# A change to a kernel

A Trainium2 kernel in raw Bass. Each change is traced through the code before it is run; then its result is given, and at the end why.

## The inputs

From the reference program:

~~~python
D_MODEL = 1024
BATCH = 1
SEQ = 512
DEPTH = 1
HEAD_DIM = 64
ROPE_THETA = 10000.0
RMS_EPS = 1e-6
NEG_INF = -1e30
Q_BLOCK = 64
A_HEADS = 8
IDX_HEADS = 8
IDX_DIM = 32
DSA_TOPK_MAX = 256
B_HEADS = 8
B_KV_HEADS = 2
B_GROUP = B_HEADS // B_KV_HEADS
CMP_LEN = 32
CMP_STRIDE = 16
CMP_HIDDEN = 128
SLC_LEN = 64
SLC_TOPN = 16
WINDOW = 512
N_GROUPS = 4
EXPERTS_PER_GROUP = 8
N_EXPERTS = N_GROUPS * EXPERTS_PER_GROUP
TOP_K_INNER = 2
D_EXPERT = 256
MOE_BLOCK = 256
IN_SPLITS = (A_HEADS * HEAD_DIM, HEAD_DIM, HEAD_DIM, IDX_HEADS * IDX_DIM, IDX_DIM, IDX_HEADS,
             B_HEADS * HEAD_DIM, 6 * B_KV_HEADS * HEAD_DIM, 3 * B_HEADS, D_MODEL, D_MODEL)
IN_WIDTH = sum(IN_SPLITS)
SPLIT_POINTS = tuple(int(v) for v in np.cumsum(IN_SPLITS)[:-1])
N_HEADS = 8
QK_NOPE_DIM = 128
QK_ROPE_DIM = 64
V_HEAD_DIM = 128
Q_LORA_RANK = 3 * D_MODEL // 8
KV_LORA_RANK = D_MODEL // 4
Q_BLOCK_2 = 128
CONV_CHANNELS = D_MODEL
CONV_WIDTH = 31
D_FF = 4 * D_MODEL
N_BRANCHES = 2
def setup_inputs(seed=0):
    out = dict(first_inputs(seed))
    for name, value in second_inputs(seed + 1).items():
        if name != "x":
            out[name + "_2"] = value
    for name, value in third_inputs(seed + 2).items():
        if name != "x":
            out[name + "_3"] = value
    return out
def setup_inputs(seed=0):
    import zlib
    import numpy as np
    out = dict(_drawn_inputs(seed))
    spreads = {}
    factors = {'b_group': 8.0, 'fox_bf_3': 4.84}
    for name, (base, spread) in spreads.items():
        noise = np.random.default_rng([zlib.crc32(name.encode()), seed]).standard_normal(out[name].shape)
        drawn = base * np.exp(spread * noise) if base else spread * noise
        out[name] = jnp.asarray(drawn.astype(out[name].dtype))
    for name, factor in factors.items():
        out[name] = (out[name] * factor).astype(out[name].dtype)
    return out
~~~

## The kernel

This version passes the check below. Parts that the changes do not touch are left out, as marked.

~~~python
from collections import deque
from contextlib import ExitStack
import numpy as np
import concourse.bass as bass
from concourse import mybir
ALU = mybir.AluOpType
ACT = mybir.ActivationFunctionType
F32 = mybir.dt.float32
F32R = mybir.dt.float32r
U32 = mybir.dt.uint32
I32 = mybir.dt.int32
AX = mybir.AxisListType.X
P = 128
# ... lines 14 to 73 left out
class Signal:
    def __init__(self, sem):
        self.sem, self.n, self.at = sem, 0, {}
    def __call__(self, key):
        return self.sem, self.at.get(key, 0)
# ... lines 79 to 87 left out
class Lane:
    def __init__(self, engine, own, ends, name):
        self.go, self.own, self.ends, self.name = engine, own, ends, name
        self.passed, self.last, self.tile = {}, None, 0
    def wait_ge(self, sem, val):
        if val and self.passed.get(sem, 0) < val:
            self.passed[sem] = val
            self.go.wait_ge(sem, val)
    def inc(self, signal, key=None, by=1):
        signal.n += by
        if key is not None:
            assert signal.at.get(key, signal.n) == signal.n, key
            signal.at[key] = signal.n
        self.last = (signal.sem, signal.n)
        return signal.sem, by
    def end(self, stage):
        self.ends[stage, self.name] = self.last
    def ended(self, stage, name):
        return self.ends.get((stage, name)) or (self.own.sem, 0)
class Slab:
    def __init__(self, slot, pieces, before):
        self.slot, self.pieces, self.before, self.freed, self.also = slot, pieces, before, None, []
# ... lines 110 to 114 left out
def build(nc, a, out):
    with ExitStack() as ctx:
# ... lines 117 to 124 left out
        KB = 1024
# ... lines 126 to 162 left out
        mm, tp = signal("s_mm"), signal("s_tp")
        ev, hi, own_a = signal("s_ev"), signal("s_hi"), signal("s_act")
        dv, lo, own_v = signal("s_dv"), signal("s_lo"), signal("s_dve")
# ... lines 166 to 182 left out
        def vcol(name, k):
            return vec[:, VCOL[name] + k:VCOL[name] + k + 1]
# ... lines 185 to 203 left out
        tiles, in_pair, next_pair, low_on_pool = [], {}, [0], set()
# ... lines 205 to 219 left out
        def act_hi(e, upto):
            while e.tile <= min(upto, e.tile_end):
                t = e.tile
                e.wait_ge(*landed(tiles[t][0]))
                if tiles[t][4] is not None:
                    e.wait_ge(*mm(("tile", tiles[t][4])))
                A_(e).activation(pair_of(t)[0], tiles[t][1], ACT.Copy).then_inc(*e.inc(hi, ("hi", t)))
                e.tile += 1
        def dve_lo(e, upto):
            while e.tile <= min(upto, e.tile_end):
                t = e.tile
                if t in low_on_pool:
                    e.tile += 1
                    continue
                e.wait_ge(*hi(("hi", t)))
                p = pair_of(t)
                e.go.tensor_tensor(p[1], tiles[t][1], p[0].bitcast(F32), ALU.subtract).then_inc(*e.inc(lo, ("lo", t)))
                e.tile += 1
# ... lines 238 to 250 left out
        def products(e, bank, pairs, key):
            n = len(pairs)
            for j, (lt, rt) in enumerate(pairs):
                i = e.go.matmul(bank, lt, rt, start=j == 0, stop=j == n - 1)
            i.then_inc(*e.inc(mm, key))
# ... lines 256 to 265 left out
        def turns(e, items, key):
# ... lines 267 to 269 left out
            i.then_inc(*e.inc(tp, key))
# ... lines 271 to 278 left out
            e.go.tensor_tensor(N.acc[:], N.acc[:], N.square(k)[:], ALU.add).then_inc(*e.inc(dv, (N.tag, "add", k)))
# ... lines 280 to 604 left out
        class Turns:
# ... lines 606 to 623 left out
            def take(self, e, key, dst, src):
                e.wait_ge(*tp(key))
# ... lines 626 to 798 left out
        def att1_act(e):
            e.tile_end = gate_t[15]
            e.wait_ge(*dv(("roped", len(turned_) - 1)))
            for t in range(LAST):
                if t < NU:
# ... lines 804 to 807 left out
                    e.wait_ge(*tp(("t", t - 4, 1 if t >= 4 and units1[t - 4][0] == "c" else 0)))
# ... lines 809 to 830 left out
        def att1_dve(e):
            e.tile_end = gate_t[15]
            side = side0 = sel = None
            for t in range(LAST):
                if t < NU:
# ... lines 836 to 839 left out
                    if kind == "c":
                        e.wait_ge(*tp(("t", t - 4, 0)))
# ... lines 842 to 899 left out
                if t in fin_at:
# ... lines 901 to 912 left out
                    if br in (0, 3) and i >= 2:
                        e.wait_ge(*tp(("turn", i - 2, br == 3)))
# ... lines 915 to 922 left out
        class Merge:
            def __init__(self, tag, gate, gcol, yw, src, high, low, done, free, dst, add, rot, bias=None, lead=0):
# ... lines 925 to 934 left out
                for what, m in self.order:
                    sw_, v = held[m // 4][what == "wy"]
                    tile(sw_, v[:, :, P * (m % 4):P * (m % 4) + P], 8)
                    mine = self.wy if what == "wy" else self.tiles
# ... lines 939 to 941 left out
        def merge_pe(e, M, src, then=None, banks=None, begun=0):
# ... lines 943 to 958 left out
        def merge_act(e, M, ready=None, then=None):
            for n, (what, m) in enumerate(M.order):
# ... lines 961 to 968 left out
                if what == "gate":
                    e.wait_ge(*mm(("tile", M.tiles[m])))
# ... lines 971 to 977 left out
        def merge_dve(e, M, then=None, between=None):
# ... lines 979 to 1025 left out
        for j in range(16):
# ... lines 1027 to 1029 left out
            yE_t.append(len(tiles) - 1)
# ... lines 1031 to 1036 left out
        E_END = len(tiles)
        def mixE_act(e):
            e.tile_end = E_END - 1
            act_hi(e, yE_t[1])
            for w_ in range(2):
                e.wait_ge(*tp(("turn", NT - 1, w_ == 0)))
# ... lines 1043 to 1055 left out
            for j in range(16):
                e.wait_ge(*mm(("tile", yE_t[j])))
                act_hi(e, yE_t[j] + 2)
# ... lines 1059 to 1063 left out
            for m in range(8):
                act_hi(e, oE[m] + 2)
                e.wait_ge(*dv(("xE", m)))
# ... lines 1067 to 1069 left out
        def grown(e, k):
            e.go.activation(h[:, k, :], x[:, k, :], ACT.Copy, scale=vcol("norm_ffn", k)).then_inc(*e.inc(ev, ("h2", k)))
        def mixE_dve(e):
            e.tile_end = E_END - 1
            for w_ in range(2):
                e.wait_ge(*tp(("turn", NT - 1, w_ == 1)))
# ... lines 1076 to 1079 left out
            dve_lo(e, yE_t[1])
# ... lines 1081 to 1085 left out
            for m in range(8):
# ... lines 1087 to 1089 left out
                e.go.tensor_scalar(lw[:, m, :], lw[:, m, :], vcol("norm_ffn", m), None, ALU.mult).then_inc(*e.inc(dv, ("lw", m)))
                dve_lo(e, yE_t[2 * m] + 2)
                e.wait_ge(*mm(("tile", yE_t[2 * m])))
                e.wait_ge(*ev(("sgate", 8 + m)))
                e.go.tensor_tensor(merged1[:, m, :], ba, gates1[m], ALU.mult).then_inc(*e.inc(dv, ("yE", 2 * m)))
                dve_lo(e, yE_t[2 * m + 1] + 2)
                e.wait_ge(*mm(("tile", yE_t[2 * m + 1])))
                e.go.tensor_tensor(tm[m % 2][:], bb, gates1[8 + m], ALU.mult).then_inc(*e.inc(dv, ("yE", 2 * m + 1)))
# ... lines 1098 to 1102 left out
            for m in range(8):
                dve_lo(e, oE[m] + 2)
                e.wait_ge(*mm(("tile", oE[m])))
                e.go.tensor_tensor(x[:, m, :], x[:, m, :], ps[m % 3][:], ALU.add).then_inc(*e.inc(dv, ("xE", m)))
# ... lines 1107 to 1109 left out
        def mixE_pe(e):
# ... lines 1111 to 1114 left out
            for j in range(16):
                w_ = j % 2
                e.wait_ge(*dv(("yE", j - 6)))
# ... lines 1118 to 1124 stand in the diff
        def logits(e, k):
            e.wait_ge(*dv(("lw", k)))
            e.wait_ge(*dv(("xE", k)))
# ... lines 1128 to 1130 left out
        HALF, NMAIN, NB = 64, 16, 24
# ... lines 1132 to 1144 left out
        YO = 80 * KB + 4 * room.top
        yo_hi, yo_lo = at("yo_hi", YO, [P, 1024], F32R), at("yo_lo", YO + 4 * KB, [P, 1024], F32R)
# ... lines 1147 to 1150 left out
        onehot = [at(f"onehot{j}", 80 * KB + 4 * room.top + 2 * KB * j, [P, 512], F32R) for j in range(2)]
# ... lines 1152 to 1173 left out
        def tokens_sp(e):
            e.wait_ge(*dv(("yE", 15)))
# ... lines 1176 to 1210 left out
        def route_act(e):
# ... lines 1212 to 1218 left out
            for i in range(NT):
                for c in range(2):
                    e.wait_ge(*tp(("row", i, c)))
# ... lines 1222 to 1236 left out
        def route_dve(e):
# ... lines 1238 to 1242 left out
            gm, gx, pg, v1, dd, x1, den, v2 = c4
# ... lines 1244 to 1246 left out
            e.wait_ge(*tp("lg"))
# ... lines 1248 to 1269 left out
            step(g.tensor_tensor(dd, v2, v1, ALU.subtract), "esub")
# ... lines 1271 to 1329 left out
        def to_tokens(e, bb):
# ... lines 1331 to 1333 left out
            e.wait_ge(*mm(("cb", bb - 2, 7)))
            e.go.scalar_tensor_tensor(out=onehot[bb % 2][:], in0=slot_of[1][:], scalar=slots_, in1=tabs[:, 2, :],
                                      op0=ALU.is_equal, op1=ALU.add).then_inc(*e.inc(dv, ("onehot", bb)))
            e.wait_ge(*e.last)
        def gather(e, bb):
            s = (in_xg if bb < NMAIN else in_xh)[bb % 2]
            e.wait_ge(*tp(("x", bb - 2, 1)))
# ... lines 1341 to 1348 left out
        moe_w = [[None, None] for _ in range(2 * NB)]
        moe_order = [(h_, 1) for h_ in range(RING)] + [(h_, 0) for h_ in range(RING)]
        moe_order += [(h_, q) for h_ in range(RING, 2 * NB) for q in range(2)]
        for h_, q in moe_order:
# ... lines 1353 to 1355 left out
            j = slab(sl, [(v, w_[h_] if h_ < 2 * NMAIN else w_)])
            slabs[j].freed = (mm, ("gu", h_ // 2)) if q == 0 else (mm, ("dn", h_ // 2, 1))
            if h_ < RING:
                slabs[j].also += [(mm, ("tile", E_END - 1))] if q == 0 else [(mm, ("tile", yE_t[15])), (dv, ("yE", 15))]
            moe_w[h_][q] = (j, v.rearrange("p (k n) -> p k n", n=1024 if q else 512))
        slabs[moe_w[4][0][0]].also += [(tp, ("row", NT - 1, 1))]
        M1 = len(slabs)
        def more_sp(e):
            for h_ in range(2 * NMAIN, 2 * NB):
                q = h_ - 2 * NMAIN
# ... lines 1366 to 1373 left out
            e.wait_ge(*mm(("gu", NB - 1)))
        BACK = [ps[j] for j in (0, 1, 3, 4, 5, 6, 7, 3)]
# ... lines 1376 to 1381 stand in the diff
                    h_ = slice(HALF * r, HALF * r + HALF)
                    i = e.go.matmul(bank[h_, :], rows[:, h_], weights[r], start=start, stop=stop)
                    if stop:
                        i.then_inc(*e.inc(mm, key if r else None))
            def turn_x(bb, before):
                e.wait_ge(*(in_xg if bb < NMAIN else in_xh)[bb % 2](("x", bb)))
                for c in range(2):
                    e.wait_ge(*dv(("xm", before, c)))
# ... lines 1390 to 1392 left out
            def down(bb):
# ... lines 1394 to 1396 left out
                for c in range(2):
                    e.wait_ge(*dv(("y", bb - 1, c)))
                    e.wait_ge(*dv(("xm", bb - 1, 5 + c)))
# ... lines 1400 to 1410 stand in the diff
                    e.wait_ge(*ev(("wrow", k)))
            turn_x(b0, b0 - 1)
            for bb in range(b0, b1):
# ... lines 1414 to 1418 left out
                for k in range(8):
                    two_products(e, ps[2], xgT[bb % 2][:, k, :], [moe_w[2 * bb + r][0][1][:, k, :] for r in range(2)],
# ... lines 1421 to 1434 stand in the diff
                    e.wait_ge(*tp(("x", bb, c)))
                    e.wait_ge(*mm(("gu", bb - 2)))
                    e.go.activation(xgT[bb % 2][:, 4 * c:4 * c + 4, :].rearrange("p a b -> p (a b)"), ps[c][:], ACT.Copy
                                    ).then_inc(*e.inc(ev, ("x", bb, c)))
            def high(bb):
                for c in range(2):
                    e.wait_ge(*mm(("dn", bb, c)))
                    e.wait_ge(*mm(("cb", bb - 1, 7)))
                    e.go.activation(yo_hi[:, 512 * c:512 * c + 512], ps[6 + c][:], ACT.Copy).then_inc(*e.inc(ev, ("y", bb, c)))
            turned_x(b0)
            for bb in range(b0, b1):
# ... lines 1446 to 1448 left out
                e.wait_ge(*tp(("g", bb)))
                e.go.activation(tm[bb % 2][:, 256:512], ps[2][:, 0:256], ACT.Copy).then_inc(*e.inc(ev, ("g", bb)))
                if bb + 1 < b1:
                    turned_x(bb + 1)
# ... lines 1453 to 1467 stand in the diff
                e.go.scalar_tensor_tensor(out=g[:, 0:256], in0=g[:, 0:256], scalar=wslot[:, bb % 2:bb % 2 + 1], in1=ps[2][:, 256:512],
                                          op0=ALU.mult, op1=ALU.mult).then_inc(*e.inc(dv, ("up", bb)))
            if b0:
                for bb in range(b0, b0 + 2):
                    place(e, bb)
            weights_of(e, b0)
            for bb in range(b0, b1):
                if bb + 2 < b1:
                    place(e, bb + 2)
# ... lines 1477 to 1483 stand in the diff
                low(bb)
                if bb == 1:
                    nf, g4 = (vec[:, VCOL[n_]:VCOL[n_] + 8] for n_ in ("norm_final", "norm_mix_pre_2"))
                    e.go.tensor_tensor(gain34, nf, g4, ALU.mult).then_inc(*e.inc(dv, "gain34"))
                if bb == 4:
                    e.wait_ge(*in_pos(2))
# ... lines 1490 to 1497 stand in the diff
            src = a["positions_2"]
            e.go.dma_start(posi2, bass.AP(tensor=src.tensor, offset=src.offset, ap=[[0, P], [1, 512]])
                           ).then_inc(*e.inc(in_pos, 2, 16))
# ... lines 1501 to 1514 stand in the diff
        hpV = (at("hpv_hi", YO + 8 * KB, [P, 8, 512], F32R), at("hpv_lo", 128 * KB, [P, 8, 512], F32R))
        squares = (at("sq3", 64 * KB, [P, 8, 512]), at("sq4", 112 * KB, [P, 8, 512]))
        r34, r3row = tm[5], tm[4]
        def extra_added(e):
            e.wait_ge(*dv(("xm", NB - 1, 7)))
        def back_act(e):
            def square(n, k0, k1):
                for k in range(k0, k1):
                    e.go.activation(squares[n][:, k, :], x[:, k, :], ACT.Square, scale=(1.0, vcol("norm_final", k))[n]
# ... lines 1524 to 1526 left out
            act_hi(e, qk_t[0])
            for k in range(8):
                e.wait_ge(*dv(("xm", NMAIN - 1, k)))
                e.go.activation(hpV[0][:, k, :], x[:, k, :], ACT.Copy, scale=gain34[:, k:k + 1]).then_inc(*e.inc(ev, ("hpV", k)))
            act_hi(e, qk_t[1])
            square(0, 0, 8)
            square(1, 0, 3)
            act_hi(e, qk_t[2])
            square(1, 3, 8)
            e.go.activation(col[:, 1:2], eps, ACT.Sqrt).then_inc(*e.inc(own_a))
            act_hi(e, qk_t[3])
# ... lines 1538 to 1540 left out
            act_hi(e, qk_t[4])
            e.wait_ge(*dv("mean4"))
            e.go.activation(r2, roots[1], ACT.Sqrt, bias=eps).then_inc(*e.inc(ev, "root4"))
        def back_dve(e):
# ... lines 1545 to 1554 left out
            dve_lo(e, qk_t[0])
# ... lines 1556 to 1559 left out
            dve_lo(e, qk_t[1])
            fold(0, n3.acc)
            dve_lo(e, qk_t[2])
            fold(1, n4.acc)
            dve_lo(e, qk_t[3])
# ... lines 1565 to 1578 left out
            dve_lo(e, qk_t[4])
# ... lines 1580 to 1591 left out
        MOE_END = mm, ("dn", NB - 1, 1)
# ... lines 1593 to 1614 left out
        for t in fill_t[6:]:
            low_on_pool.add(t)
            slabs[tiles[t][0]].freed = (pl, ("lo", t))
        K1 = len(slabs)
        for s in range(K0, K1):
            if slabs[s].before is None:
# ... lines 1621 to 1633 left out
        def p2_pe(e):
# ... lines 1635 to 1668 left out
            e.wait_ge(*ev("r3row"))
# ... lines 1670 to 1681 left out
        def p2_act(e):
# ... lines 1683 to 1693 left out
            e.go.activation(r3row[:], n3.bank[:], ACT.Copy).then_inc(*e.inc(ev, "r3row"))
# ... lines 1695 to 1703 left out
            act_hi(e, fill_t[2])
# ... lines 1705 to 1707 left out
        def fill_act(e, j):
# ... lines 1709 to 1714 left out
            act_hi(e, fill_t[j] + 2)
        def fill_dve(e, j):
# ... lines 1717 to 1720 left out
            dve_lo(e, fill_t[j] + 2)
# ... lines 1722 to 1733 left out
        def conv_dve(e, n):
            for _ in range(n):
# ... lines 1736 to 1739 left out
                if k == 0:
# ... lines 1741 to 1747 left out
                    i = e.go.tensor_scalar(b, u, cw[:, m, 0:1], vcol("conv_b_2", m), ALU.mult, ALU.add)
# ... lines 1749 to 1759 left out
        def scaled(e, N, dst, src, gain, tag):
            for k in range(N.K):
                e.go.scalar_tensor_tensor(out=dst[:, k, :], in0=src[:, k, :], scalar=vcol(gain, k), in1=N.bank[:], op0=ALU.mult,
# ... lines 1763 to 1767 left out
        def p2_dve(e):
# ... lines 1769 to 1771 left out
            def norm(k0, k1):
                for k in range(k0, k1):
                    e.wait_ge(*pl(("hpN", k - 2)))
                    e.go.scalar_tensor_tensor(out=hpn_u(k)[:], in0=x[:, k, :], scalar=gain34[:, k:k + 1], in1=r34[:],
                                              op0=ALU.mult, op1=ALU.mult).then_inc(*e.inc(dv, ("hpN", "u", k)))
            e.wait_ge(*ev("r34"))
            take(0)
            dve_lo(e, qk_t[5])
# ... lines 1780 to 1784 left out
            dve_lo(e, fill_t[0])
            take(4)
            e.wait_ge(*dv(("nq", "add", 2)))
            norm(0, 3)
            dve_fold(e, n_kv, 1)
            take(5)
            dve_lo(e, fill_t[1])
            norm(3, 6)
            dve_recip(e, n_q)
            norm(6, 8)
            dve_lo(e, fill_t[2])
# ... lines 1796 to 1806 left out
                                   ).then_inc(*e.inc(dv, "kr" if h_ else None))
            e.wait_ge(*dv("pad2"))
# ... lines 1809 to 1818 stand in the diff
        FILL2 = 34
        CONV2 = 7
        turns2 = Turns([("t2", t) for t in range(NU2)], lambda k: False, (2,))
# ... lines 1822 to 1846 left out
        def head2_pe(e, hh, part):
            w_, w = uq[hh // 4]
            if part == "qr":
# ... lines 1850 to 1854 left out
                products(e, ps[3][:], [(w[:, k, o:o + P], cq[:, k, :]) for k in range(3)], ("qr", hh))
            elif part == "qn":
                o = P * (hh % 4)
                e.wait_ge(*(ev(("vv", hh - 1)) if hh % 2 else ev(("qr", hh))))
                products(e, ps[3][:], [(w[:, k, o:o + P], cq[:, k, :]) for k in range(3)], ("qn", hh))
            elif part == "kn":
                e.wait_ge(*landed(s_kv))
                e.wait_ge(*ev(("qn", hh)))
                products(e, ps[3][:], [(kv_v[:, 0, k, P * hh:P * hh + P], ckv[:, k, :]) for k in range(2)], ("kn", hh))
# ... lines 1864 to 1900 left out
        def att2_pe(e):
# ... lines 1902 to 1913 left out
            for t in range(STEPS2):
                middle = (dealt(t - 1) + dealt(t) + 1) // 2
                ahead = units2[t][0] + 1 if t < NU2 and units2[t][0] < 7 else None
                if t < NU2:
# ... lines 1918 to 1923 left out
                    products(e, ps[t % 2][:, 0:n], [(qn[:, P * i:P * i + P], kn[:, 0:n]),
                                                       (roped_pair(hh)[:, P * i:P * i + P], kr[hh % 2][:, 0:n])],
                             ("s2", t))
                if ahead is not None and units2[t][1] in MIDWAY:
                    head2_pe(e, ahead, MIDWAY[units2[t][1]])
                fill_pe(e, middle)
                if t == NU2 + 1:
                    e.wait_ge(*ev(("e2", NU2 - 2)))
                    pe_tile(e, mN[0].tiles[0], ps[0][:], hpN)
                if 0 <= t - 2 < NU2:
# ... lines 1934 to 1940 left out
                    r.then_inc(*e.inc(tp, ("t2", t - 2)))
                if 0 <= t - 3 < NU2:
# ... lines 1943 to 1947 left out
                    products(e, ps[4][:, P * i:P * i + P], [(vv[:, P * j:P * j + P], p[:, P * j:P * j + P]) for j in range(i + 1)],
                             ("o2", t - 3))
                fill_pe(e, dealt(t))
                if ahead is not None and units2[t][1] in ENDING:
                    head2_pe(e, ahead, ENDING[units2[t][1]])
        def att2_act(e):
            for part in ("qr", "qn", "kn", "vv"):
                head2_act(e, 0, part)
            for t in range(STEPS2):
                ahead = units2[t][0] + 1 if t < NU2 and units2[t][0] < 7 else None
                if t < NU2:
# ... lines 1959 to 1961 left out
                    e.wait_ge(*tp(("t2", t - 4)))
                    e.go.activation(s[:, 0:n], ps[t % 2][:, 0:n], ACT.Exp, bias=m[:, 0:1], scale=-1.0, accum_out=m[:, 2:3]
                                    ).then_inc(*e.inc(ev, ("e2", t)))
# ... lines 1965 to 1970 stand in the diff
                    e.wait_ge(*mm(("o2", t - 3)))
                    e.go.activation(oT[:, hh, :], ps[4][:], ACT.Copy).then_inc(*e.inc(ev, ("oT", hh)))
                if ahead is not None and units2[t][1] in MIDWAY:
# ... lines 1974 to 1976 left out
                if ahead is not None and units2[t][1] in ENDING:
                    head2_act(e, ahead, ENDING[units2[t][1]])
# ... lines 1979 to 1984 stand in the diff
                    e.wait_ge(*dv(("rc2", t - 1)))
                    e.wait_ge(*tp(("t2", t - 3)))
                    e.go.tensor_scalar(dg[(t - 1) % 2], ident, sm[(t - 1) % 12][:, 3:4], None, ALU.mult).then_inc(*e.inc(pl, ("dg2", t - 1)))
                for j in fills_at(t):
                    if j + 2 < 16:
                        u = fill_t[j + 2]
                        e.wait_ge(*hi(("hi", u)))
                        p = pair_of(u)
# ... lines 1993 to 1998 stand in the diff
                    e.wait_ge(*ev(("e2", t - 1)))
                    e.go.reciprocal(m[:, 3:4], m[:, 2:3]).then_inc(*e.inc(dv, ("rc2", t - 1)))
                if t < NU2:
# ... lines 2002 to 2006 left out
                if t < NU2 and units2[t][1] == 2 and units2[t][0] < 7 and units2[t][0] % 2:
                    head2_dve(e, units2[t][0] + 1)
# ... lines 2009 to 2014 stand in the diff
        n_ln = Norm("nln", 8, D, tm[4], tm[5:7], roots[0], ps[7])
        def ln_pe(e, m):
            if m == 3:
                e.wait_ge(*dv(("qr", 7)))
                e.wait_ge(*pl(("cvadd", 7)))
                products(e, ps[6][:], [(ones, tm[7][:])], "cvsum")
# ... lines 2021 to 2032 left out
        def ln_act(e, m):
# ... lines 2034 to 2039 left out
            if m == 7:
                for k in range(8):
                    e.wait_ge(*dv(("cvn", k)))
                    e.go.activation(cv[:, k, :], cv[:, k, :], ACT.Silu, bias=vcol("conv_ln_b_2", k)).then_inc(*e.inc(ev, ("cvs", k)))
        def last_taps(e, n):
            conv_dve(e, 8 if n < 8 else len(taps2))
        def ln_dve(e, m):
            if m == 4:
                e.wait_ge(*mm("cvsum"))
                e.wait_ge(*tp(("t2", NU2 - 1)))
# ... lines 2050 to 2065 left out
        next_pair[0] = tiles[fill_t[14]][3]
        hiN = at("hpm_hi", 128 * KB, [P, 8, 512], F32R)
        mN = [Merge("mNa", w2, 2752, a["w_o_attn_2"], oT, hiN, at("oT_lo", 96 * KB, [P, 8, 512], F32R), lambda k: ev(("oT", k)),
                    [(mm, ("o2", NU2 - 1))], merged2, False, rot, lead=2)]
        mN.append(Merge("mNb", w2, 3776, a["w_pw2_2"], cv, hiN, at("cv_lo", 80 * KB, [P, 8, 512], F32R), lambda k: ev(("cvs", k)),
                        [(mm, ("tile", mN[0].wy[7]))], merged2, True, rot, "b_pw2_2", lead=1))
        oN = [t for c in range(2) for t in stream(next(rot), a["w_out_2"], [(512 * c, 512)])]
        slabs[N_FIRST].also.append((mm, ("qn", 7)))
        slabs[N_FIRST + 1].also += [(mm, ("s2", NU2 - 1)), (mm, ("qn", 7)), (pl, ("lo", fill_t[15]))]
        N_END = len(tiles)
        n6 = Norm("n6", 8, D, tm[3], tm[4:6], roots[1], ps[7])
        n7 = Norm("n7", 8, D, tm[0], tm[1:3], roots[0], ps[6])
        def mixN_act(e):
            e.tile_end = N_END + 1
            merge_act(e, mN[0], None, lambda m: ln_act(e, m))
            merge_act(e, mN[1])
            e.wait_ge(*mm(("tile", mN[1].tiles[7])))
            split_act(e, hpN, merged2, "hpN2", lambda k: dv(("mNb", "used", k)))
            for m in range(8):
                act_hi(e, oN[m] + 2)
# ... lines 2086 to 2089 left out
            for m in range(8):
                e.wait_ge(*pl(("x6", m)))
                e.go.activation(hpN[0][:, m, :], x[:, m, :], ACT.Copy, scale=vcol("norm_mlp_pre_2", m)).then_inc(*e.inc(ev, ("hpF", m)))
            act_root_of(e, n7)
        def add_norm(e, N, src, gain, tag, then):
            dve_recip(e, N)
            dve_row(e, N)
            for k in range(8):
                e.go.scalar_tensor_tensor(out=src[:, k, :], in0=src[:, k, :], scalar=vcol(gain, k), in1=N.bank[:], op0=ALU.mult,
# ... lines 2099 to 2107 left out
        def norm_split_dve(e, N, gain, hp, tag, bufs, then=None):
# ... lines 2109 to 2112 left out
            for k in range(8):
                e.wait_ge(*dv((tag, k - len(bufs))))
                e.go.scalar_tensor_tensor(out=bufs[k % len(bufs)][:], in0=x[:, k, :], scalar=vcol(gain, k), in1=N.bank[:], op0=ALU.mult,
# ... lines 2116 to 2118 left out
                if then is not None:
# ... lines 2120 to 2204 left out
        def ffn_act(e):
# ... lines 2206 to 2234 left out
            for k in range(8):
                e.wait_ge(*pl(("x8", k)))
                e.go.activation(hpU[0][:, k, :], x[:, k, :], ACT.Copy, scale=vcol("norm_g_3", k)).then_inc(*e.inc(ev, ("hpU", k)))
# ... lines 2238 to 2302 left out
        ml_t, gz_t, fox_t, pool_t = [], [], [], []
        for hh in range(4):
# ... lines 2305 to 2311 left out
        for hh in range(8):
# ... lines 2313 to 2351 left out
        def gates_act(e):
# ... lines 2353 to 2360 left out
            e.tile_end = len(tiles) - 1
            act_hi(e, tG + 2)
# ... lines 2363 to 2369 left out
            act_hi(e, tG + 3)
# ... lines 2371 to 2374 left out
            act_hi(e, tG + 4)
            tap0(1)
            act_hi(e, tG + 5)
# ... lines 2378 to 2380 left out
            act_hi(e, tG + 6)
# ... lines 2382 to 2384 left out
            act_hi(e, tG + 7)
# ... lines 2386 to 2399 left out
        def take0(e, q):
            e.wait_ge(*mm(("tile", ml_t[0][q])))
            dst = tm[7][:]
            if q < 4:
                e.wait_ge(*dv(("M", "cv", 0, q - 2)))
                dst = raws[q % 2][:, 3:515]
            e.go.tensor_tensor(dst, SM.bank(q, 0)[:], r9[:], ALU.mult).then_inc(*e.inc(dv, ("M", "ev", q, 0)))
# ... lines 2407 to 2411 left out
        def gates_dve(e):
# ... lines 2413 to 2416 left out
            def norm(k0, k1):
                for k in range(k0, k1):
                    e.wait_ge(*pl(("hp3", k - 3)))
                    g.scalar_tensor_tensor(out=tm[4 + k % 3][:], in0=x[:, k, :], scalar=vcol("norm_g_3", k), in1=r9[:], op0=ALU.mult,
                                           op1=ALU.mult).then_inc(*e.inc(dv, ("hp3", "u", k)))
# ... lines 2422 to 2431 left out
            take0(e, 0)
            dve_lo(e, tG + 3)
            conv3_dve(e, 0, 0)
            norm(0, 1)
            take0(e, 1)
            dve_lo(e, tG + 4)
            conv3_dve(e, 0, 1)
            take0(e, 2)
            dve_lo(e, tG + 5)
# ... lines 2441 to 2447 left out
            take0(e, 3)
            dve_lo(e, tG + 6)
            conv3_dve(e, 0, 3)
# ... lines 2451 to 2457 stand in the diff
        def gates_dve2(e):
            e.wait_ge(*tp("cols"))
# ... lines 2460 to 2472 left out
        plan_m, NM = plan3(4, (0, 1, 2, 3, 4, 5, "row", "v0", "v1"), ((0, 1), (2, 3), (4, "row"), (5, "v0")), ("v1",))
        unit3 = [(hh, i) for hh in range(8) for i in (3, 2, 1, 0)]
        EARLY = tuple(("M", "ev", q, 0) for q in range(6))
        class Stage3:
            def __init__(self, tag, plan, n, units, lag):
                self.tag, self.units, self.lag = tag, units, lag
                keys, self.nth, self.evicted = [], {}, []
                for t in range(-1, n):
# ... lines 2481 to 2484 left out
                    for q, hh in plan[t]:
                        if q in ("v0", "v1", "v"):
# ... lines 2487 to 2493 left out
            def bank_free(self, q, hh):
                j = self.nth[q, hh]
                return self.took(self.evicted[j - 2]) if j >= 2 else (ev.sem, 0)
# ... lines 2497 to 2504 left out
            return 2 * hh + q if q < 2 else 8 + 2 * hh + q - 2
# ... lines 2506 to 2511 stand in the diff
            if first_ == 0:
                e.wait_ge(*lo(("lo", gz_t[j])))
                e.wait_ge(*(SM.took(SM.evicted[j - 2]) if j < 2 else dv(("M", "w", 14))))
            p = pair_of(gz_t[j])
# ... lines 2516 to 2518 left out
            if first_ == 16:
                i.then_inc(*e.inc(mm, ("tile", gz_t[j])))
        def ml_pe(e):
# ... lines 2522 to 2525 left out
            for t in range(-1, NM):
                if 0 <= t < 16:
# ... lines 2528 to 2533 left out
                    products(e, ps[t % 2][:, 0:n], [(buf[:, c, P * i:P * i + P], buf[:, 2 + c, 0:n]) for c in range(2)], ("M", "s", t))
# ... lines 2535 to 2539 left out
                if 0 <= t - 3 < 16:
# ... lines 2541 to 2546 left out
                    products(e, ps[4 + (t - 3) % 2][:, 0:256], [(p[:, P * j:P * j + P], buf[:, 4 + j // 2, 256 * (j % 2):256 * (j % 2) + 256])
# ... lines 2548 to 2553 left out
                for q, hh in plan_m[t]:
                    if q in ("v0", "v1"):
                        key = ("M", q, hh)
                        b = turnsM.bank(key)
                        e.wait_ge(*SM.took(("M", "ev", 4 if q == "v0" else 5, hh)))
# ... lines 2559 to 2561 left out
                    if q == "row":
# ... lines 2563 to 2566 left out
                        products(e, SM.bank(q, hh)[:], spread(aM, 4, hh), ("M", "row", hh))
# ... lines 2568 to 2574 left out
                if GZ_STEP <= t < GZ_STEP + 3 * GZ_EARLY:
                    j, part = divmod(t - GZ_STEP, 3)
                    gz_portion(e, j, 8 * part)
        def ml_take(e, key, mine):
            if turnsM.on_dve(key) != mine:
# ... lines 2580 to 2593 left out
        def ml_act(e):
# ... lines 2595 to 2604 left out
            for t in range(-1, NM):
# ... lines 2606 to 2618 left out
                for q, hh in plan_m[t]:
                    if q in ("v0", "v1"):
# ... lines 2621 to 2630 left out
                    act_hi(e, ml_t[hh][q] + 2)
# ... lines 2632 to 2639 left out
                    else:
                        e.wait_ge(*tp(("M", "v0", hh) if q == 5 else ("M", "v1", hh - 1)))
                        e.go.activation(tm[7][:], b[:], ACT.Copy).then_inc(*e.inc(ev, ("M", "ev", q, hh)))
# ... lines 2643 to 2650 stand in the diff
                    hh, i = unit3[t]
                    n = P * (i + 1)
                    if i == 3:
                        e.wait_ge(*ev(("M", "ev", "row", hh)))
                    e.wait_ge(*tp(("M", "t", t - 3)))
                    e.go.tensor_tensor(tm[t % 3][:, 0:n], hb3[(hh + 1) % 2][:, 6, 0:n], cm(i), ALU.add).then_inc(*e.inc(dv, ("M", "wt", t)))
            for t in range(-1, NM):
# ... lines 2658 to 2672 left out
                if 0 <= t - 3 < 16:
# ... lines 2674 to 2676 left out
                    e.wait_ge(*tp(("M", "ot", t - 7)))
# ... lines 2678 to 2682 left out
                    e.go.tensor_scalar(m[:, 5:6], m[:, 4:5], 1.0 / 256, 1e-6, ALU.mult, ALU.add).then_inc(*e.inc(dv, ("M", "ms", t - 4)))
# ... lines 2684 to 2688 left out
                    e.go.tensor_scalar(oM(t - 5), oM(t - 5), m[:, 7:8], None, ALU.mult).then_inc(*e.inc(dv, ("M", "on", t - 5)))
                if 0 <= t - 6 < 16:
# ... lines 2691 to 2699 stand in the diff
                            gates_dve2(e)
                    elif hh:
                        dve_lo(e, ml_t[hh][q] + 2)
# ... lines 2703 to 2710 stand in the diff
            e.wait_ge(*ev(("M", "sq", 15)))
            for j, t in enumerate(gz_t):
# ... lines 2713 to 2715 left out
        def gz_act(e):
            for j, t in enumerate(gz_t):
                act_hi(e, t + 2)
# ... lines 2719 to 2724 left out
        def gz_dve(e):
# ... lines 2726 to 2728 left out
            for j, t in enumerate(gz_t):
                dve_lo(e, t + 2)
                k = j // 4 * 2 + j % 2
                e.wait_ge(*ev(("gz", j)))
                if j % 4 < 2:
                    i = e.go.scalar_tensor_tensor(out=y3[:, k, :], in0=y3[:, k, :], scalar=vcol("ml_norm_g_3", k), in1=tm[j % 3][:],
# ... lines 2735 to 2759 left out
        def fox_pe(e):
# ... lines 2761 to 2763 left out
            for t in range(-1, NF):
                if 0 <= t < 32:
# ... lines 2766 to 2769 left out
                    products(e, ps[t % 2][:, 0:n], [(buf[:, 0, P * i:P * i + P], buf[:, 1, 0:n])], ("F", "s", t))
# ... lines 2771 to 2775 left out
                if 0 <= t - 3 < 32:
# ... lines 2777 to 2781 left out
                    products(e, ps[4 + (t - 3) % 2][:, 0:P], [(p[:, P * j:P * j + P], buf[:, 2, P * j:P * j + P]) for j in range(i + 1)],
# ... lines 2783 to 2787 left out
                for q, hh in plan_f[t]:
# ... lines 2789 to 2795 left out
                    if q == "row":
# ... lines 2797 to 2799 left out
                        products(e, SF.bank(q, hh)[:], [(every, Bc_hi[:]), (every, Bc_lo[:])], ("F", "row", hh))
                    else:
                        pe_tile(e, fox_t[hh][q], SF.bank(q, hh)[:], hp3)
        def fox_take(e, key, mine):
            if turnsF.on_dve(key) != mine:
# ... lines 2805 to 2811 left out
            elif key[1] == "ot":
                hh, i = unit3[key[2]]
                e.wait_ge(*tp(key))
# ... lines 2815 to 2821 left out
        def fox_act(e):
            for t in range(-1, NF):
# ... lines 2824 to 2830 left out
                for q, hh in plan_f[t]:
# ... lines 2832 to 2847 left out
                    elif q == 2:
                        e.wait_ge(*tp(("F", "v", hh - 1)))
# ... lines 2850 to 2854 left out
        def fox_dve(e):
            def wt(t):
                if 0 <= t < 32:
# ... lines 2858 to 2861 left out
                    e.wait_ge(*tp(("F", "t", t - 4)))
                    e.go.tensor_tensor(tm[t % 4][:, 0:n], fb[hh % 2][:, 3, 0:n], cm(i), ALU.add).then_inc(*e.inc(dv, ("F", "wt", t)))
            for t in range(-1, NF):
# ... lines 2865 to 2876 left out
                if 0 <= t - 3 < 32:
# ... lines 2878 to 2880 left out
                    e.wait_ge(*tp(("F", "ot", t - 7)))
# ... lines 2882 to 2930 left out
        def pool_dve(e):
            def out_(g):
                for m in range(2):
# ... lines 2934 to 2936 left out
                    e.go.scalar_tensor_tensor(out=y3[:, k, :], in0=ps[3 + k % 3][:], scalar=vcol("pool_scale_3", k), in1=tm[k % 4][:],
# ... lines 2938 to 2940 left out
            for g in range(4):
                for m in range(2):
                    j = 4 * g + m
                    dve_lo(e, pool_t[g][m] + 2)
# ... lines 2945 to 2961 left out
                for q in (2, 3):
                    dve_lo(e, pool_t[g][q] + 2)
# ... lines 2964 to 2970 left out
        def out3_act(e):
            e.wait_ge(*mm(("tile", m3[2].tiles[7])))
            split_act(e, hp3, merged3, "hpO", lambda k: dv(("m3c", "used", k)))
            for m in range(8):
                act_hi(e, o3_t[m] + 2)
# ... lines 2976 to 2978 left out
        def out3_dve(e):
            split_dve(e, hp3, merged3, "hpO")
            for m in range(8):
                dve_lo(e, o3_t[m] + 2)
# ... lines 2983 to 3006 left out
        def load_slabs(e, upto):
            while e.tile < upto:
                s = slabs[e.tile]
                if s.before is not None:
# ... lines 3011 to 3016 left out
        def sp_program(e):
# ... lines 3018 to 3027 left out
            load_slabs(e, M0 + 4 * NMAIN)
            if_more(e, extra_blocks(e), more_sp, [land[i] for i in GU_SLOT + DN_SLOT])
# ... lines 3030 to 3037 left out
        def pe_program(e):
            p1_pe(e)
            att1_pe(e)
            mixE_pe(e)
# ... lines 3042 to 3048 stand in the diff
            ffn_pe(e)
            gates_pe(e)
# ... lines 3051 to 3058 left out
        def act_program(e):
# ... lines 3060 to 3064 left out
            moe_act(e, 0, NMAIN)
            if_more(e, v, lambda e: (moe_act(e, NMAIN, NB), extra_added(e)), [ev])
# ... lines 3067 to 3080 left out
        def dve_program(e):
            p1_dve(e)
            att1_dve(e)
            mixE_dve(e)
# ... lines 3085 to 3091 stand in the diff
            mixN_dve(e)
            ffn_dve(e)
# ... lines 3094 to 3102 left out
        def pool_program(e):
            for r in out_row:
                e.wait_ge(*r("row"))
            moe_pool(e, 0, NMAIN)
            if_more(e, extra_blocks(e), lambda e: moe_pool(e, NMAIN, NB), [])
# ... lines 3108 to 3118 left out
        total = {s.sem: s.n for s in signals}
# ... lines 3120 to 3174 left out
~~~

## The check

Each version is built for the chip and then run in the instruction-level simulator with its race detector on. The run must end, and the outputs must be finite and agree with the reference within bounds. A version can fail by a data race, a semaphore race, a deadlock, NaN or inf, wrong values, a read of memory that it has not written, or a refusal by the build. The simulator fills memory that was never written with NaN and refuses most reads of bytes that still belong to an earlier tile. The race detector takes semaphore waits and drains, with what follows from them, as order. Queue order serves between TensorE's matmuls and transposes, except in the row-tile case below; on another engine it does not order a compute instruction's write after an earlier compute instruction's read, whatever the distance. It also counts as data races, when nothing orders them, two engines on one PSUM bank and 32-partition quadrant, reads included; two matmuls from different row tiles of one tiling mode into one bank and quadrant; and two Pool instructions in which different Q7 cores both read or both write the same 16 partitions, the cores being counted from each operand's start partition. A wait on an engine's compute instruction covers its earlier compute instructions. Most reads of SBUF or PSUM bytes last written under another tensor's name are refused, padding included.

## Change 1, to the kernel above

~~~diff
--- before.py
+++ after.py
@@ -1118,7 +1118,7 @@
                 pe_tile(e, yE_t[j], ps[j % 6][:], brE[w_], (lambda k: dv(("brE", w_, k))) if j < 2 else None)
             idle_products(e, ps[6], 3)
             for m in range(8):
-                e.wait_ge(*dv(("yE", 15) if m < 3 else ("xE", m - 3)))
+                e.wait_ge(*dv(("yE", 12 + m) if m < 3 else ("xE", m - 3)))
                 pe_tile(e, oE[m], ps[m % 3][:], hpE, (lambda k: dv(("hpE2", k))) if m == 0 else None)
                 if m:
                     logits(e, m - 1)
@@ -1376,6 +1376,14 @@
         def moe_pool(e, b0, b1):
             for bb in range(b0, b1):
                 gather(e, bb)
+        def back_pe(e, bb, d):
+            e.wait_ge(*dv(("onehot", bb)))
+            e.wait_ge(*dv(("y", bb, 0 if d < 4 else 1)))
+            e.wait_ge(*(dv(("xm", bb, 2)) if d == 7 else dv(("xm", bb - 1, 7))))
+            products(e, BACK[d][:], [(y_[:, P * d:P * d + P], onehot[bb % 2][:]) for y_ in (yo_hi, yo_lo)], ("cb", bb, d))
+        def last_back_pe(e, bb):
+            for d in range(8):
+                back_pe(e, bb, d)
         def moe_pe(e, b0, b1):
             def two_products(e, bank, rows, weights, start, stop, key):
                 for r in range(2):
@@ -1400,11 +1408,6 @@
                     for k in range(2):
                         two_products(e, ps[6 + c], tm[bb % 2][:, 256 + P * k:256 + P * k + P],
                                      [moe_w[2 * bb + r][1][1][:, k, 512 * c:512 * c + 512] for r in range(2)], k == 0, k == 1, ("dn", bb, c))
-            def back(bb, d):
-                e.wait_ge(*dv(("onehot", bb)))
-                e.wait_ge(*dv(("y", bb, 0 if d < 4 else 1)))
-                e.wait_ge(*(dv(("xm", bb, 2)) if d == 7 else dv(("xm", bb - 1, 7))))
-                products(e, BACK[d][:], [(y_[:, P * d:P * d + P], onehot[bb % 2][:]) for y_ in (yo_hi, yo_lo)], ("cb", bb, d))
             if b0 == 0:
                 for k in range(2):
                     e.wait_ge(*ev(("slots", k)))
@@ -1421,14 +1424,14 @@
                                  k == 0, k == 7, ("gu", bb))
                 if bb > b0:
                     for d in range(8):
-                        back(bb - 1, d)
+                        back_pe(e, bb - 1, d)
                 e.wait_ge(*dv(("up", bb)))
                 turns(e, [(ps[2][:, P * k:P * k + P], tm[bb % 2][:, P * k:P * k + P]) for k in range(2)], ("g", bb))
                 if bb + 1 < b1:
                     turn_x(bb + 1, bb - 1)
                 down(bb)
-            for d in range(8):
-                back(b1 - 1, d)
+            if b1 == NB:
+                last_back_pe(e, b1 - 1)
         def moe_act(e, b0, b1):
             def turned_x(bb):
                 for c in range(2):
@@ -1453,15 +1456,18 @@
                 high(bb)
                 if bb == 6:
                     act_sines(e, "a2", 0)
+        def add_dve(e, bb, d):
+            e.wait_ge(*mm(("cb", bb, d)))
+            e.go.tensor_tensor(x[:, d, :], x[:, d, :], BACK[d][:], ALU.add).then_inc(*e.inc(dv, ("xm", bb, d)))
+        def last_add_dve(e, bb):
+            for d in range(8):
+                add_dve(e, bb, d)
         def moe_dve(e, b0, b1):
             def low(bb):
                 for c in range(2):
                     e.wait_ge(*ev(("y", bb, c)))
                     h_ = slice(512 * c, 512 * c + 512)
                     e.go.tensor_tensor(yo_lo[:, h_], ps[6 + c][:], yo_hi[:, h_].bitcast(F32), ALU.subtract).then_inc(*e.inc(dv, ("y", bb, c)))
-            def add(bb, d):
-                e.wait_ge(*mm(("cb", bb, d)))
-                e.go.tensor_tensor(x[:, d, :], x[:, d, :], BACK[d][:], ALU.add).then_inc(*e.inc(dv, ("xm", bb, d)))
             def up(bb):
                 g = tm[bb % 2]
                 e.wait_ge(*ev(("silu", bb)))
@@ -1477,7 +1483,7 @@
                 up(bb)
                 if bb > b0:
                     for d in range(8):
-                        add(bb - 1, d)
+                        add_dve(e, bb - 1, d)
                 to_tokens(e, bb)
                 if bb + 1 < b1:
                     weights_of(e, bb + 1)
@@ -1490,8 +1496,8 @@
                     e.go.tensor_copy(tm[4][:], posi2).then_inc(*e.inc(own_v))
                     e.wait_ge(*e.last)
                     dve_angles(e, "a2", 0, tm[4][:], tm[4][:], tm[5][:])
-            for d in range(8):
-                add(b1 - 1, d)
+            if b1 == NB:
+                last_add_dve(e, b1 - 1)
         posi2 = tm[5][:].bitcast(I32)
         def pos2_sp(e):
             e.wait_ge(*dv(("n2", "recip")))
@@ -1501,14 +1507,23 @@
         def extra_blocks(e):
             e.wait_ge(*dv("eidi"))
             return e.go.value_load(eidi[0:1, 16:17], min_val=0, max_val=16)
-        def if_more(e, v, body, mine):
-            was, seen = [s.n for s in mine], dict(e.passed)
+        def if_more(e, v, body, mine, last=None):
+            was, seen, at_last = [s.n for s in mine], dict(e.passed), e.last
             with e.go.If(v > 0):
+                if last is not None:
+                    last(e)
                 body(e)
             with e.go.Else():
-                for s, n in zip(mine, was):
-                    e.go.wait_ge(s.sem, n)
-                    e.go.sem_inc(s.sem, s.n - n)
+                all_ = [s.n for s in mine]
+                if last is not None:
+                    for s, n in zip(mine, was):
+                        s.n = n
+                    e.passed, e.last = dict(seen), at_last
+                    last(e)
+                for s, n in zip(mine, all_):
+                    e.go.wait_ge(s.sem, s.n)
+                    e.go.sem_inc(s.sem, n - s.n)
+                    s.n = n
             e.passed = seen
         n3 = Norm("n3", 8, D, tm[0], None, roots[0], ps[7])
         n4 = Norm("n4", 8, D, tm[6], None, roots[1], ps[6])
@@ -1809,10 +1824,6 @@
             e.wait_ge(*ev("r3row"))
             for j in range(P2_FILL):
                 fill_dve(e, j)
-                if j >= 2:
-                    for k in range(4 * j - 8, 4 * j - 4):
-                        e.go.scalar_tensor_tensor(out=x[:, k, :], in0=x[:, k, :], scalar=vcol("norm_final", k), in1=r3row[:],
-                                                  op0=ALU.mult, op1=ALU.mult).then_inc(*e.inc(dv, ("x3", k)))
         units2 = [(hh, i) for hh in range(8) for i in (3, 2, 1, 0)]
         NU2 = len(units2)
         STEPS2 = NU2 + 3
@@ -1965,6 +1976,7 @@
                 if 0 <= t - 2 < NU2:
                     i, p = units2[t - 2][1], tm[4 + (t - 2) % 2]
                     e.wait_ge(*mm(("o2", t - 4)))
+                    e.wait_ge(*dv(("x3", 7)))
                     turns2.take(e, ("t2", t - 2), p[:, 0:P * (i + 1)], turns2.bank(("t2", t - 2))[:, 0:P * (i + 1)])
                 if 0 <= t - 3 < NU2 and units2[t - 3][1] == 0:
                     hh = units2[t - 3][0]
@@ -1979,6 +1991,8 @@
                 if t == NU2:
                     e.tile_end = N_END + 1
                     act_hi(e, mN[0].tiles[0])
+                if t == NU2 + 1:
+                    act_hi(e, mN[0].tiles[1])
         def att2_pool(e):
             for t in range(STEPS2):
                 if 0 <= t - 1 < NU2:
@@ -1993,6 +2007,9 @@
                         e.go.tensor_tensor(p[1], tiles[u][1], p[0].bitcast(F32), ALU.subtract).then_inc(*e.inc(pl, ("lo", u)))
         def att2_dve(e):
             head2_dve(e, 0)
+            for k in range(8):
+                e.go.scalar_tensor_tensor(out=x[:, k, :], in0=x[:, k, :], scalar=vcol("norm_final", k), in1=r3row[:],
+                                          op0=ALU.mult, op1=ALU.mult).then_inc(*e.inc(dv, ("x3", k)))
             for t in range(STEPS2):
                 if 0 <= t - 1 < NU2:
                     m = sm[(t - 1) % 12]
@@ -2009,6 +2026,8 @@
                 if t == NU2:
                     e.tile_end = N_END + 1
                     dve_lo(e, mN[0].tiles[0])
+                if t == NU2 + 2:
+                    dve_lo(e, mN[0].tiles[1])
                 conv_dve(e, CONV2)
                 for j in fills_at(t):
                     fill_dve(e, j)
@@ -2451,7 +2470,10 @@
             norm(1, 3)
             take0(e, 4)
             dve_lo(e, tG + 7)
-            norm(3, 8)
+            norm(3, 5)
+            e.wait_ge(*tp(("M", "v0", 0)))
+            take0(e, 5)
+            norm(5, 8)
         def constant(name, n):
             c = C(name)[0:n, 0:1]
             return bass.AP(tensor=c.tensor, offset=c.offset, ap=[c.ap[0], [0, 512]])
@@ -2506,6 +2528,7 @@
         def vM(hh, q):
             return hb3[(hh + 1) % 2][:, 4:6, :].rearrange("p a (c n) -> p (a c) n", n=256)[:, :, P * q:P * q + P]
         GZ_STEP, GZ_EARLY = 12, 3
+        GZ_SPLIT = {GZ_STEP + 2: 2, GZ_STEP + 5: 3, GZ_STEP + 8: 4}
         def gz_bank(j):
             return ps[(6, 7, 0, 1, 2)[j % 5]]
         def gz_portion(e, j, first_):
@@ -2643,8 +2666,8 @@
                     if 1 <= q <= 4:
                         silu(hh, q - 1)
                 exp(t + 1)
-                if t == GZ_STEP + 2:
-                    act_hi(e, gz_t[2])
+                if t in GZ_SPLIT:
+                    act_hi(e, gz_t[GZ_SPLIT[t]])
         def ml_dve(e):
             def wt(t):
                 if 0 <= t < 16:
@@ -2691,9 +2714,6 @@
                     ml_take(e, ("M", "ot", t - 6), True)
                 for q, hh in plan_m[t]:
                     if q in ("v0", "v1"):
-                        if q == "v1" and hh == 0:
-                            e.wait_ge(*tp(("M", "v0", 0)))
-                            take0(e, 5)
                         ml_take(e, ("M", q, hh), True)
                     elif q == "row":
                         if hh == 0:
@@ -2703,8 +2723,8 @@
                         if q < 4:
                             conv3_dve(e, hh, q)
                 wt(t + 1)
-                if t == GZ_STEP + 2:
-                    dve_lo(e, gz_t[2])
+                if t in GZ_SPLIT:
+                    dve_lo(e, gz_t[GZ_SPLIT[t]])
         def gz_pe(e):
             for key in SM.keys[-2:]:
                 e.wait_ge(*turnsM.taken(key))
@@ -3042,7 +3062,8 @@
             route_pe(e)
             v = extra_blocks(e)
             moe_pe(e, 0, NMAIN)
-            if_more(e, v, lambda e: (moe_pe(e, NMAIN, NB), extra_added(e)), [mm, tp])
+            if_more(e, v, lambda e: (moe_pe(e, NMAIN, NB), extra_added(e)), [mm, tp],
+                    lambda e: last_back_pe(e, NMAIN - 1))
             p2_pe(e)
             att2_pe(e)
             mixN_pe(e)
@@ -3085,7 +3106,7 @@
             route_dve(e)
             v = extra_blocks(e)
             moe_dve(e, 0, NMAIN)
-            if_more(e, v, lambda e: moe_dve(e, NMAIN, NB), [dv, own_v])
+            if_more(e, v, lambda e: moe_dve(e, NMAIN, NB), [dv, own_v], lambda e: last_add_dve(e, NMAIN - 1))
             back_dve(e)
             p2_dve(e)
             att2_dve(e)
~~~

### Trace

1. The diff, hunk by hunk:
 - `mixE_pe`: for m = 0..2 the wait on `("yE", 15)` becomes `("yE", 12 + m)`; banks ps[0..2], operand hpE.
 - `back` and `add` become `back_pe` and `add_dve`, with `last_back_pe` and `last_add_dve`; banks BACK, signals mm and dv.
 - `moe_pe` and `moe_dve` do the last block's back/add only when `b1 == NB`.
 - `if_more` takes `last`, and its Else branch is rewritten.
 - The x3 scaling moves from `p2_dve` to `att2_dve`; `att2_act` gains a wait on `("x3", 7)`; it touches x and r3row = tm[4].
 - `mN[0].tiles[1]` is split at t = NU2+1 (ACT) and NU2+2 (DVE).
 - `take0(e, 5)` moves from `ml_dve` into `gates_dve`.
 - `GZ_SPLIT` adds splits of gz tiles 3 and 4.
 - The PE and DVE programs pass `last` to `if_more`.

2. `mixE_pe`. Does product oE[m] overwrite a bank that DVE still reads? Products yE_t[j] go to ps[j % 6]: j = 12 to ps[0], 13 to ps[1], 14 to ps[2], 15 to ps[3]. oE[m] goes to ps[m % 3]: 0, 1, 2. Waiting on yE 12, 13, 14 therefore names the reader of each bank. The operand is guarded by `dv(("hpE2", k))` at m = 0. For m >= 3, `("xE", m - 3)` is unchanged. This closes.

3. `back_pe` bodies. The waits on onehot, y and xm are word for word those of `back`, and BACK exists before use. `moe_pe(e, 0, NMAIN)` now stops after block 15's down products, and block 15's back sits in `last` of both branches. In the If branch the order is `last(e)`, then `body(e)`, so block 15 still comes before block 16. With b1 = 24 = NB the body does block 23's back itself. No block is lost on PE or DVE.

4. `if_more` with `last` given, on PE with mine = [mm, tp]. Let mm be W at entry; `last` adds 8 and the body adds B.
 - After the If branch is traced, s.n = W+8+B, so `all_` holds W+8+B.
 - In Else, `for s, n in zip(mine, was): s.n = n` puts mm back to W. `last(e)` raises it to W+8 and records the same ("cb", 15, d) values, which satisfies the assert in `Lane.inc`.
 - The loop then waits for W+8 and adds B, and s.n ends at W+8+B.
 - `e.passed` is restored to `seen`, so no wait skipped later depends on one branch. The DVE call behaves alike with dv.
 These two calls are sound.

5. `if_more` without `last`. ACT calls `if_more(e, v, lambda e: (moe_act(e, NMAIN, NB), extra_added(e)), [ev])`, so last is None. Which count does its Else branch wait for?
 - The old lines read `for s, n in zip(mine, was): e.go.wait_ge(s.sem, n)` and `e.go.sem_inc(s.sem, s.n - n)`: wait for the entry count W, then add B.
 - The new code resets `s.n` to `was` only under `if last is not None:`. With None, s.n stays W+B after the If branch's body was traced, and `all_` is W+B too.
 - The loop emits `wait_ge(ev, W+B)` and then `sem_inc(ev, 0)`.
 B is above zero: the body increments ev with ("x", bb, c), ("g", bb) and ("y", bb, c) for the eight blocks 16..23.

6. Can anything bring ev from W to W+B on the Else path? The body's ev increments are in the untaken branch. The printed ev increments belong to ACT functions, and the key ranges are only credited by the Else's own `sem_inc`, which now comes after the wait and adds 0. ACT's later increments, such as ("hpV", k) in `back_act`, stand behind the wait on the same queue. ACT would wait for ever whenever Else runs.

7. SP makes the same kind of call: `if_more(e, extra_blocks(e), more_sp, [land[i] for i in GU_SLOT + DN_SLOT])`. The land signals would be awaited at counts whose DMAs are in the untaken body, and SP's later slab loads would never be issued. Pool passes `[]`, so its loop is empty. Two engines stall, therefore.

8. Which branch runs? The test is `v > 0`, with v loaded from `eidi[0:1, 16:17]`. The main pass has NMAIN = 16 blocks of two halves of HALF = 64 rows: 32 halves, one per expert of 32. With two experts chosen per token, 512 * 2 = 1024 places over 32 experts average 32, half of the 64 rows. The extra eight blocks are an overflow path. `b_group` is scaled by 8, which skews the groups, so overflow is not excluded by the printed lines. Block weights and routing lines are left out, so the value of v is not provable here. The layout (a fixed main pass, an all-or-nothing surplus pass) points to Else as the ordinary path.

9. x3 scaling. Could tm[4] be overwritten before DVE reads it as r3row? `p` is tm[4 + (t - 2) % 2], written by ACT's `turns2.take` from t = 2; `turns2` has `lambda k: False`, so DVE never takes. The added `e.wait_ge(*dv(("x3", 7)))` precedes that take. DVE issues x3 before its loop, and its ("r3row") wait remains in `p2_dve`. `norm` reads x earlier on the same DVE; the order between that read and the in-place write rests on left-out waits and on those of `head2_dve`.

10. `mN[0].tiles[1]`. STEPS2 = 32 + 3 = 35, so t runs to 34: NU2+1 = 33 and NU2+2 = 34 are both reached. `dve_lo` waits for `hi`, and `act_hi` waits for the slab and the previous user of the pair. The stream order is left out; nothing printed shows a cycle.

11. `take0(e, 5)`. It waits for tp ("M", "v0", 0), whose source, take0(4), precedes it. norm(5, 8) now stands behind that turn. PE must reach the turn without hp3 pieces 5..7; the plan and the lines before the turn are left out, so a cycle is neither shown nor excluded.

12. `GZ_SPLIT`: {14: 2, 17: 3, 20: 4}, the same on ACT and DVE, and step 14 is the old entry. `gz_portion` takes tiles 0..2 only; the split of tile 3 or 4 waits in `act_hi` for the previous user of its pair, gz tile 0 or 1, whose last part PE issues at step 14 or 17, before the split at step 17 or 20. Nothing fails here.

13. Weighing. The certain fault of code is step 5: without `last`, Else waits for counts that only the untaken branch produces. It bites once v is 0, the likely routing outcome, and it would stop ACT and SP before back_act. If overflow occurs on the check's inputs, the If branch runs and the fault stays hidden. The forecast is a hang.

Verdict before the run: it deadlocks (chance of passing: 30 in 100).

### Result

The version deadlocked.

~~~text
DeadlockException: Deadlock detected!
simulate(): machine quiescent with 28 timeline(s) still parked — deadlock:
  core 0 I-14478: parked on SemWait { wait: SyncWait { sync_type: semaphore, id: 102, ant_name: Some("s_ev"), wait_mode: sem_ge_imm, wait_value: Some(491), wait_reg: None }, receive_overhead_ns: 4 }
  core 0 I-18584: parked on SemWait { wait: SyncWait { sync_type: semaphore, id: 103, ant_name: Some("s_hi"), wait_mode: sem_ge_imm, wait_value: Some(56), wait_reg: None }, receive_overhead_ns: 7 }
  core 0 I-21808: parked on SemWait { wait: SyncWait { sync_type: semaphore, id: 102, ant_name: Some("s_ev"), wait_mode: sem_ge_imm, wait_value: Some(526), wait_reg: None }, receive_overhead_ns: 35 }
[cut]
~~~

## Trying a fix

Step 5 found it. `I-14478` parked on `s_ev` at 491 is likely ACT's Else wait for W+B; `s_hi` at 56 and `s_ev` at 526 then likely wait for ACT's later work. The reset to `was` must also run without `last`, which cures SP's call too.

~~~diff
--- before.py
+++ after.py
@@ -1516,7 +1516,7 @@
             with e.go.Else():
                 all_ = [s.n for s in mine]
+                for s, n in zip(mine, was):
+                    s.n = n
                 if last is not None:
-                    for s, n in zip(mine, was):
-                        s.n = n
                     e.passed, e.last = dict(seen), at_last
                     last(e)
~~~

Without `last`, Else again waits for W and adds B, so ACT and SP go on; with `last`, PE and DVE emit what they emitted before. Every count still ends at the If branch's total. The deadlock came before the moved x3 scaling, the early `take0(e, 5)` and the `GZ_SPLIT` tiles were exercised, so a second fault there may show; their printed waits look sufficient, though left-out lines carry part of the order. Chance of passing: 81 in 100.

The patched version passed the check.

The run confirms that restoring the entry counts for callers without `last` lets the program end with right values; the patched version was not run on a chip. Since the patch alters only instructions of such callers' Else branches, this run took Else. The surplus pass stays untried. The patch cures the fault and gives up no part of the change. The moves of x3, `take0(e, 5)` and the tiles ran only together.

## Why change 1 failed

A wait can be met only by increments on the path that runs; the rule comes from the code. Before the change, Else waited for the count `n` taken from `was` and added `s.n - n`, with no condition on the caller, so ACT's and SP's counts were met by work issued before the `If`. A chip taking Else would hang as well, since the semaphore never reaches the count.

The trace in hindsight. Step 5 decided it, and steps 6 and 7 carried it to ACT and SP. Step 8 rested on left-out routing lines and took Else as the ordinary path; the deadlock, and a repair confined to the Else branch, bear that out for these inputs. The patched version keeps the moves questioned in steps 9, 10 and 11, so the doubts there about x's order, a cycle in the stream and a cycle around `take0(e, 5)` are settled for the simulator on these inputs; the lines behind them remain unprinted.

To carry over. When a helper that traces two branches is changed, run it by hand for each kind of caller, those that omit an optional argument included: every count that the second branch waits for must be reached without the first branch's increments, whether the traced counts are set back, as in the patch, or the entry counts are used directly, as before the change.
